# A change to a kernel

A Trainium2 kernel in Tile for eight cores. Each change is traced through the code before it is run; then its result is given, and at the end why.

## The inputs

From the reference program:

~~~python
D_MODEL = 1024
BATCH = 1
SEQ = 1024
DEPTH = 1
D_MIX = D_MODEL
HEAD_DIM = 128
GM_HEADS = 4
GM_WIDTH = GM_HEADS * HEAD_DIM
GM_CHUNK = 128
DN_HEADS = 4
DN_DK = 128
DN_DV = 128
DN_KEY = DN_HEADS * DN_DK
DN_VAL = DN_HEADS * DN_DV
DN_CHUNK = 64
CONV_W = 4
D_IN = 2 * GM_WIDTH + 2 * DN_KEY + 2 * DN_VAL + 2 * DN_HEADS
N_EXPERTS = 32
TOP_K = 4
D_FF = D_MODEL
SWIGLU_LIMIT = 7.0
SWIGLU_ALPHA = 1.702
MOE_BLOCK = 128
EPS = 1e-6
kernel_name = "hymba_gmlp_gdn_moe_layer"
_drawn_inputs = setup_float32
def setup_float32(seed: int = 0) -> dict:
    key = jax.random.key(0)
    ks = jax.random.split(key, 20)
    f32 = jnp.float32
    nrm = lambda k, shape, scale: jax.random.normal(k, shape, f32) * scale
    gain = lambda k, shape: 1.0 + 0.02 * jax.random.normal(k, shape, f32)
    dt = jnp.exp(jax.random.uniform(ks[8], (DEPTH, DN_HEADS), f32, np.log(1e-3), np.log(1e-1)))
    return {
        "x": nrm(ks[0], (BATCH, SEQ, D_MODEL), 1.0),
        "norm_mix_g": gain(ks[1], (DEPTH, D_MODEL)),
        "w_in": nrm(ks[2], (DEPTH, D_MODEL, D_IN), D_MODEL ** -0.5),
        "gm_norm_g": gain(ks[3], (DEPTH, GM_HEADS, HEAD_DIM)),
        "gm_ws": nrm(ks[4], (DEPTH, GM_HEADS, GM_CHUNK, GM_CHUNK), GM_CHUNK ** -0.5),
        "gm_bs": gain(ks[5], (DEPTH, GM_HEADS, GM_CHUNK)),
        "dn_conv_w": nrm(ks[6], (DEPTH, CONV_W, 3 * DN_KEY), CONV_W ** -0.5),
        "dn_a_log": jnp.log(jax.random.uniform(ks[7], (DEPTH, DN_HEADS), f32, 1.0, 16.0)),
        "dn_dt_bias": dt + jnp.log(-jnp.expm1(-dt)),
        "dn_norm_g": gain(ks[9], (DEPTH, DN_DV)),
        "w_out": nrm(ks[10], (DEPTH, D_MIX, D_MODEL), D_MIX ** -0.5),
        "norm_ffn_g": gain(ks[11], (DEPTH, D_MODEL)),
        "router_w": nrm(ks[12], (DEPTH, D_MODEL, N_EXPERTS), D_MODEL ** -0.5),
        "router_b": nrm(ks[13], (DEPTH, N_EXPERTS), 0.01),
        "exp_w_gu": nrm(ks[14], (DEPTH, N_EXPERTS, D_MODEL, 2 * D_FF), D_MODEL ** -0.5),
        "exp_b_gu": nrm(ks[15], (DEPTH, N_EXPERTS, 2 * D_FF), 0.01),
        "exp_w_down": nrm(ks[16], (DEPTH, N_EXPERTS, D_FF, D_MODEL), D_FF ** -0.5),
        "exp_b_down": nrm(ks[17], (DEPTH, N_EXPERTS, D_MODEL), 0.01),
        "final_norm_g": gain(ks[18], (D_MODEL,)),
    }
def setup_float32(seed=0):
    import zlib
    import numpy as np
    out = dict(_drawn_inputs(seed))
    spreads = {}
    factors = {'gm_norm_g': 2.924, 'exp_b_gu': 8.0, 'exp_b_down': 8.0, 'final_norm_g': 2.9}
    for name, (base, spread) in spreads.items():
        noise = np.random.default_rng([zlib.crc32(name.encode()), seed]).standard_normal(out[name].shape)
        drawn = base * np.exp(spread * noise) if base else spread * noise
        out[name] = __import__('jax').numpy.asarray(drawn.astype(out[name].dtype))
    for name, factor in factors.items():
        out[name] = (out[name] * factor).astype(out[name].dtype)
    return out
def setup_inputs():
    return {k: jnp.asarray(v).astype(jnp.bfloat16) for k, v in setup_float32(0).items()}
~~~

## The kernel

This version passes the check below. Parts that the changes do not touch are left out, as marked.

~~~python
import concourse.bass as bass
from concourse import mybir
from concourse.libnrt import PhysicalAddress, get_dma_mask_from_physical, logical_to_physical_core_id
F32 = mybir.dt.float32
BF = mybir.dt.bfloat16
U32 = mybir.dt.uint32
I32 = mybir.dt.int32
AF = mybir.ActivationFunctionType
OP = mybir.AluOpType
PSUM = bass.MemoryType.PSUM
GROUPS = [list(range(8))]
EPS = 1e-6
W = 256
NJ = W // 128
NEARLY = 4
NLATER = 4
TRASH = 1024
WARM = 16
def input_shard_spec():
    ax = ("core_a", "core_b", "hbm")
    return {
        "exp_w_gu": (None, ax, None, None),
        "exp_b_gu": (None, ax, None),
        "exp_w_down": (None, ax, None, None),
    }
def kernel(tc, ins, outs):
    nc = tc.nc
    out = outs[0]
    V, A, G, T, S = nc.vector, nc.scalar, nc.gpsimd, nc.tensor, nc.sync
    pid = nc.partition_id()
    head = pid // 2
    half = pid % 2
    chunk = half * 4 + head
    hn_all = nc.dram_tensor("hn_all", [1024, 1024], BF)
    partial = [nc.dram_tensor(f"partial{n}", [1024 + 256, 512], BF) for n in range(2)]
    const_cm = tc.tile_pool(name="const", bufs=1)
    const = const_cm.__enter__()
    wpool_cm = tc.tile_pool(name="wexp", bufs=4)
    wpool = wpool_cm.__enter__()
    ps_cm = tc.tile_pool(name="ps", bufs=1, space=PSUM)
    psp = ps_cm.__enter__()
    turn = [0]
    def bank(i, shape, dt=F32):
        return psp.tile(shape, dt, name=f"bank{i}", tag=f"bank{i}")
    def ps(shape, dt=F32):
        turn[0] = (turn[0] + 1) % 8
        return bank(turn[0], shape, dt)
    def cst(shape, dt, name):
        return const.tile(shape, dt, name=name, tag=name)
    tables = {"switch": None, "used": []}
    def nosync(first, then):
        tc.add_manual_dep(then.ins, first.ins.name,
                          mybir.DependencyInfo(mybir.DependencyClass.NoSync, mybir.DependencyReason.DATA),
                          reason="activation table")
    def sync(first, then):
        tc.add_manual_dep(then.ins, first.ins.name,
                          mybir.DependencyInfo(mybir.DependencyClass.Sync, mybir.DependencyReason.DATA), reason="order")
    def table(name):
        sw = A.preload_act_table_set(name)
        for u in tables["used"]:
            nosync(u, sw)
        if tables["switch"] is not None:
            nosync(tables["switch"], sw)
        tables["switch"], tables["used"] = sw, []
    def act_fn(*args, **kw):
        r_ = A.activation(*args, **kw)
        nosync(tables["switch"], r_)
        tables["used"].append(r_)
        return r_
    def rsqrt(out_, in_, n, by=None):
        G.tensor_scalar(out_, in_, n * EPS, None, OP.add)
        power(out_, out_)
        if by is not None:
            G.tensor_scalar(out_, out_, by, None, OP.mult)
    mhalf = cst([128, 4], F32, "mhalf")
    G.memset(mhalf[:], -0.5)
    def power(out_, in_):
        G.tensor_tensor(out_, in_, mhalf[:, 0:in_.shape[1]], OP.pow)
    x = ins["x"]
    w3 = ins["w_in"][0].rearrange("(k p) c -> p k c", p=128)
    S1 = tc.tile_pool(name="s1", bufs=1)
    cur = [S1.__enter__()]
    def sb(shape, dt, name, tag=None):
        return cur[0].tile(shape, dt, name=name, tag=tag or name)
    SE = tc.tile_pool(name="se", bufs=1, side="right")
    early = SE.__enter__()
    def se(shape, dt, name, tag=None):
        return early.tile(shape, dt, name=name, tag=tag or name)
    xt = se([128, 4, 1024], BF, "xt")
    rows = se([20, 128], BF, "rows")
    xh = se([4, 1024], BF, "xh")
    wab = se([128, 8, 8], BF, "wab")
    alog = sb([128, 4], BF, "alog")
    dtb = sb([128, 4], BF, "dtb")
    G.memset(xh[:], 0.0)
    for c in range(4):
        S.dma_start(xt[:, c, :], x[0, bass.ds(half * 512 + c * 128, 128), :])
    A.dma_start(rows[0:8, :], ins["norm_mix_g"][0].rearrange("(k p) -> k p", p=128))
    cwsrc = ins["dn_conv_w"][0]
    for i in (1, 0, 2):
        A.dma_start(rows[8 + 4 * i:12 + 4 * i, :], cwsrc[:, bass.ds(head * 128 + 512 * i, 128)])
    A.dma_start(xh[0:3, :], x[0, 509:512, :])
    table("natural_log_exp_and_others")
    G.dma_start(alog[:], ins["dn_a_log"][0:1, :].to_broadcast([128, 4]))
    G.dma_start(dtb[:], ins["dn_dt_bias"][0:1, :].to_broadcast([128, 4]))
    S.dma_start(wab[:], w3[:, :, 3072:3080])
    wqkv = se([128, 8, 3, 128], BF, "wqkv")
    for i in (1, 2, 0):
        S.dma_start(wqkv[:, :, i, :], w3[:, :, bass.ds(head * 128 + 1024 + 512 * i, 128)])
    wz = se([128, 8, 128], BF, "wz")
    S.dma_start(wz[:], w3[:, :, bass.ds(head * 128 + 2560, 128)])
    dng = se([128, 128], BF, "dng")
    S.dma_start(dng[:], ins["dn_norm_g"][0:1, :].to_broadcast([128, 128]))
    rows2 = se([12, 128], BF, "rows2")
    S.dma_start(rows2[0:4, :], ins["gm_bs"][0])
    S.dma_start(rows2[4:12, :], ins["norm_ffn_g"][0].rearrange("(k p) -> k p", p=128))
    wgm = se([128, 8, 1024], BF, "wgm")
    for k in range(0, 8, 4):
        S.dma_start(wgm[:, k:k + 4, :], w3[:, k:k + 4, 0:1024])
    ws = se([128, 4, 128], BF, "ws")
    S.dma_start(ws[:], ins["gm_ws"][0].rearrange("h t s -> t h s"))
    gmg = se([128, 512], BF, "gmg")
    S.dma_start(gmg[:], ins["gm_norm_g"].rearrange("o h c -> o (h c)").to_broadcast([128, 512]))
    wout = sb([128, 8, 1024], BF, "wout")
    wo3 = ins["w_out"][0].rearrange("(k p) c -> p k c", p=128)
    for k in range(0, 8, 4):
        S.dma_start(wout[:, k:k + 4, :], wo3[:, k:k + 4, :])
    xo = cst([128, 1024], BF, "xo")
    S.dma_start(xo[:], x[0, bass.ds(chunk * 128, 128), :])
    rw = cst([128, 8, 32], BF, "rw")
    S.dma_start(rw[:], ins["router_w"][0].rearrange("(k p) e -> p k e", p=128))
    rb = cst([128, 32], BF, "rb")
    S.dma_start(rb[:], ins["router_b"][0:1, :].to_broadcast([128, 32]))
    fg = cst([128, 1024], BF, "fg")
    S.dma_start(fg[:], ins["norm_ffn_g"][0:1, :].to_broadcast([128, 1024]))
# ... lines 136 to 139 left out
    fing = cst([128, 1024], BF, "fing")
    S.dma_start(fing[:], ins["final_norm_g"].rearrange("(o d) -> o d", o=1).to_broadcast([128, 1024]))
    wexp = [[None] * 3 for _ in range(4)]
    def expert_part(n):
        e, i = n // 3, n % 3
        if i < 2:
            return ins["exp_w_gu"][0, e].rearrange("(k p) c -> p k c", p=128)[:, :, i * 1024:(i + 1) * 1024]
        return ins["exp_w_down"][0, e].rearrange("(k p) c -> p k c", p=128)
    def load_expert_part(n, pool, after=None):
        wtile = pool.tile([128, 8, 1024], BF, name="wexp", tag="wexp")
        if after is not None:
            G.tensor_copy(wtile[:, 0:8:4, 0:1], after)
        for k in range(0, 8, 4):
            S.dma_start(wtile[:, k:k + 4, :], expert_part(n)[:, k:k + 4, :])
        wexp[n // 3][n % 3] = wtile
    for n in range(NEARLY):
        load_expert_part(n, wpool)
    ones_bf = cst([128, 128], BF, "ones_bf")
    V.memset(ones_bf[:], 1.0)
    lvl = sb([128, 7, 128], BF, "lvl")
    V.memset(lvl[:], -1.0)
    id_bf = cst([128, 128], BF, "id_bf")
    G.affine_select(out=id_bf[:], in_=ones_bf[:], pattern=[[-1, 128]], compare_op=OP.is_equal,
                    fill=0.0, base=0, channel_multiplier=1)
    flag = sb([128, 2], F32, "flag")
    fl_i = sb([128, 8], F32, "fl_i")
    G.iota(fl_i[:], pattern=[[1, 8]], base=0, channel_multiplier=0, allow_small_or_imprecise_dtypes=True)
    G.tensor_copy(flag[:, 0:1], fl_i[:, bass.ds(half, 1)])
    G.tensor_scalar(flag[:, 1:2], flag[:, 0:1], 32.0, None, OP.mult)
    tri = sb([128, 128], BF, "tri")
    gtx = sb([128, 128], BF, "gtx")
    ones_f = sb([128, 128], F32, "ones_f")
    id_f = cst([128, 128], F32, "id_f")
    G.affine_select(out=tri[:], in_=ones_bf[:], pattern=[[1, 128]], compare_op=OP.is_ge, fill=0.0,
                    base=0, channel_multiplier=-1)
    G.affine_select(out=gtx[:], in_=ones_bf[:], pattern=[[-1, 128]], compare_op=OP.is_ge, fill=0.0,
                    base=-1, channel_multiplier=1)
    pwarm = bank(7, [128, 512])
    for _ in range(WARM):
        T.matmul(pwarm[:], lhsT=ones_bf[:], rhs=lvl[:].rearrange("p l t -> p (l t)")[:, 0:512], start=True, stop=True)
    vecs = sb([128, 32], F32, "vecs")
    vecs_ps = bank(6, [128, 20], BF)
    T.transpose(vecs_ps[:], rows[:], id_bf[0:20, 0:20])
    V.tensor_copy(vecs[:, 0:20], vecs_ps[:])
    gmix, cw, bs, gffn = vecs[:, 0:8], vecs[:, 8:20], vecs[:, 20:24], vecs[:, 24:32]
    dg = se([128, 3, 4, 128], BF, "dg")
    def diagonals(i):
        for j in range(4):
            G.tensor_scalar(dg[:, i, j, :], id_bf[:], cw[:, 4 * i + j:4 * i + j + 1], None, OP.mult)
    ss = sb([128, 4], F32, "ss")
    sq = se([128, 2, 1024], BF, "sq")
    rr = sb([128, 4], F32, "rr")
    xT = se([128, 8, 516], BF, "xT")
    pt = [bank(i, [128, 2, 4, 128], BF) for i in range(4)]
    for c in range(4):
        if c % 2:
            V.scalar_tensor_tensor(sq[:, 1, :], xt[:, c, :], 1.0, xt[:, c, :], OP.mult, OP.mult, accum_out=ss[:, c:c + 1])
        else:
            A.activation(sq[:, 0, :], xt[:, c, :], AF.Square, accum_out=ss[:, c:c + 1])
        rsqrt(rr[:, c:c + 1], ss[:, c:c + 1], 1024)
        V.tensor_scalar(xt[:, c, :], xt[:, c, :], rr[:, c:c + 1], 32.0, OP.mult, OP.mult)
        for k in range(8):
            T.transpose(pt[k // 2][:, k % 2, c, :], xt[:, c, k * 128:(k + 1) * 128], id_bf[:])
        if c % 2:
            for k in range(8):
                to, fr = xT[:, k, c * 128 - 125:c * 128 + 131], pt[k // 2][:, k % 2, c - 1:c + 1, :].rearrange("p c t -> p (c t)")
                if k % 2:
                    A.activation(to, fr, AF.Copy, scale=gmix[:, k:k + 1])
                else:
                    V.tensor_scalar(to, fr, gmix[:, k:k + 1], None, OP.mult)
        if c == 0:
            pth = bank(6, [128, 8, 4], BF)
            for k in range(8):
                T.transpose(pth[:, k, :], xh[:, k * 128:(k + 1) * 128], id_bf[0:4, 0:4])
            hx = sb([128, 8, 4], F32, "hx")
            V.tensor_copy(hx[:], pth[:])
            hq = sb([128, 8, 4], F32, "hq")
            G.tensor_tensor(hq[:], hx[:], hx[:], OP.mult)
            hqs = sb([128, 4], F32, "hqs")
            V.tensor_reduce(out=hqs[:], in_=hq[:].rearrange("p k t -> p t k"), op=OP.add, axis=mybir.AxisListType.X)
            V.memset(ones_f[:], 1.0)
            pth2 = bank(6, [128, 4])
            T.matmul(pth2[:], lhsT=ones_f[:], rhs=hqs[:], start=True, stop=True)
            rrh = sb([128, 4], F32, "rrh")
            V.tensor_copy(rrh[:], pth2[:])
            rsqrt(rrh[:], rrh[:], 1024)
            G.tensor_scalar(rrh[:], rrh[:], flag[:, 1:2], None, OP.mult)
            G.tensor_tensor(hx[:], hx[:], gmix[:].unsqueeze(2).to_broadcast([128, 8, 4]), OP.mult)
            G.tensor_tensor(xT[:, :, 0:3], hx[:, :, 0:3], rrh[:, 0:3].unsqueeze(1).to_broadcast([128, 8, 3]), OP.mult)
            diagonals(1)
    aexp = sb([128, 4], F32, "aexp")
    act_fn(aexp[:], alog[:], AF.Exp)
    hv = sb([128, 2], F32, "hv")
    G.tensor_scalar(hv[:, 0:1], aexp[:, bass.ds(head, 1)], -1.0, None, OP.mult)
    G.tensor_copy(hv[:, 1:2], dtb[:, bass.ds(head, 1)])
    pab = bank(4, [128, 4, 8])
    for c in range(4):
        for k in range(8):
            T.matmul(pab[:, c, :], lhsT=xT[:, k, 3 + c * 128:131 + c * 128], rhs=wab[:, k, :], start=(k == 0), stop=(k == 7))
    sp = sb([128, 4], F32, "sp")
    sp2 = sb([128, 8], F32, "sp2")
# ... lines 241 to 270 left out
    dec = sb([128, 4, 128], F32, "dec")
# ... lines 272 to 288 left out
    def project(i, b0, b1):
        pp = [bank(b0, [128, 260]), bank(b1, [128, 256])]
        for h, (lo, hi) in enumerate(halves):
            for k in range(8):
                T.matmul(pp[h][:, 0:hi - lo], lhsT=wqkv[:, k, i, :], rhs=xT[:, k, lo:hi], start=(k == 0), stop=(k == 7))
            if h:
                V.tensor_copy(pre[:, i, lo:hi], pp[h][:, 0:hi - lo])
            else:
                A.activation(pre[:, i, lo:hi], pp[h][:, 0:hi - lo], AF.Copy)
    def convolve(i, pc, h):
        hs = slice(h * 256, (h + 1) * 256)
        for j in range(4):
            T.matmul(pc[:, hs], lhsT=dg[:, i, j, :], rhs=pre[:, i, h * 256 + j:h * 256 + j + 256], start=(j == 0), stop=(j == 3))
        return hs
    def squares(i, pn, h):
        hs = slice(h * 256, (h + 1) * 256)
        V.tensor_tensor(sqk[:, i, hs], act[:, i, hs], act[:, i, hs], OP.mult)
        for c in (2 * h, 2 * h + 1):
            T.matmul(pn[:, c:c + 1], lhsT=sqk[:, i, c * 128:(c + 1) * 128], rhs=ones_bf[:, 0:1], start=True, stop=True)
# ... lines 308 to 313 left out
    LT = sb([128, 4, 128], BF, "LT")
    for h in range(2):
# ... lines 316 to 319 left out
        for c in (2 * h, 2 * h + 1):
            T.matmul(pG[:, c, :], lhsT=kT[:, c * 128:(c + 1) * 128], rhs=kT[:, c * 128:(c + 1) * 128], start=True, stop=True)
        V.tensor_scalar(rden[:, c2], pn[:, c2], EPS, None, OP.add)
        V.reciprocal(dd[:, c2], rden[:, c2])
        V.tensor_tensor(dd[:, c2], dd[:, c2], beta[:, c2], OP.mult)
        for c in (2 * h, 2 * h + 1):
            V.scalar_tensor_tensor(LT[:, c, :], pG[:, c, :], dd[:, c:c + 1], dec[:, c, :], OP.mult, OP.mult)
    for li in range(7):
        s_ = 1 << li
        nb = 64 // s_
        v_ = lvl[:, li, :].rearrange("p (b f) -> p b f", f=2 * s_)
        G.affine_select(out=v_, in_=v_, pattern=[[-2 * s_, nb], [0, 2 * s_]], compare_op=OP.is_ge, fill=0.0,
                        base=-s_, channel_multiplier=1)
        G.affine_select(out=v_, in_=v_, pattern=[[2 * s_, nb], [0, 2 * s_]], compare_op=OP.is_ge, fill=0.0,
                        base=2 * s_ - 1, channel_multiplier=-1)
        G.affine_select(out=v_, in_=v_, pattern=[[0, nb], [-1, 2 * s_]], compare_op=OP.is_ge, fill=0.0,
                        base=s_ - 1, channel_multiplier=0)
    DD = [[sb([128, 2, 2, 128], BF, f"DD{g2}{i}") for i in range(2)] for g2 in range(2)]
    Tn = [sb([128, 2, 128], BF, f"Tn{g2}") for g2 in range(2)]
    idb = id_bf[:].unsqueeze(1).to_broadcast([128, 2, 128])
    for li in range(7):
        a_, b_ = li % 2, (li + 1) % 2
        for g2 in range(2):
            D, Dn = DD[g2][a_], DD[g2][b_]
            p_t = bank(g2, [128, 2, 128])
            for c in range(2):
                T.matmul(p_t[:, c, :], lhsT=LT[:, 2 * g2 + c, :], rhs=D[:, 0, c, :] if li else id_bf[:], start=True, stop=True)
            V.tensor_tensor(Tn[g2][:], p_t[:], lvl[:, li, :].unsqueeze(1).to_broadcast([128, 2, 128]), OP.mult)
            pD = bank(2 + g2, [128, 2, 2, 128])
            if li == 0:
                V.tensor_tensor(Dn[:, 0], Tn[g2][:], idb, OP.add)
            elif li < 6:
                for c in range(2):
                    T.matmul(pD[:, 0, c, :], lhsT=id_bf[:], rhs=D[:, 0, c, :], start=True, stop=False)
                    T.matmul(pD[:, 0, c, :], lhsT=D[:, 1, c, :], rhs=Tn[g2][:, c, :], start=False, stop=True)
                A.activation(Dn[:, 0], pD[:, 0], AF.Copy)
            for c in range(2):
                Dt = D[:, 1, c, :] if li else id_bf[:]
                T.matmul(pD[:, 1, c, :], lhsT=id_bf[:], rhs=Dt, start=True, stop=False)
                T.matmul(pD[:, 1, c, :], lhsT=Tn[g2][:, c, :], rhs=Dt, start=False, stop=True)
            A.activation(Dn[:, 1], pD[:, 1], AF.Copy)
    diagonals(2)
    diagonals(0)
    rk = sb([128, 4], F32, "rk")
    nk = sb([128, 4], F32, "nk")
    sc = sb([128, 8], F32, "sc")
    power(rk[:], rden[:])
    G.tensor_tensor(nk[:], rden[:], rk[:], OP.mult)
    G.tensor_tensor(sc[:, 0:4], beta[:], rk[:], OP.mult)
    G.tensor_tensor(sc[:, 4:8], rk[:], eg[:, 8:12], OP.mult)
    decm = sb([128, 4, 128], F32, "decm")
    G.tensor_tensor(decm[:], dec[:], tri[:].unsqueeze(1).to_broadcast([128, 4, 128]), OP.mult)
    rhs = sb([128, 4, 256], BF, "rhs")
    ak = sb([128, 4, 256], BF, "ak")
    pk = bank(5, [128, 4, 128], BF)
    for c in range(4):
        T.transpose(pk[:, c, :], kT[:, c * 128:(c + 1) * 128], id_bf[:])
    for c in range(4):
        V.tensor_scalar(rhs[:, c, 0:128], pk[:, c, :], eg[:, c:c + 1], None, OP.mult)
# ... lines 379 to 407 left out
    G.tensor_scalar(dngf[:], dng[:], 128.0 ** 0.5, None, OP.mult)
    G.tensor_tensor(zg[:], zg[:], dngf[:].unsqueeze(1).to_broadcast([128, 4, 128]), OP.mult)
    pnq = bank(4, [128, 4])
    for h in range(2):
# ... lines 412 to 414 left out
    V.tensor_scalar(sig[:], pnq[:], EPS, 128.0, OP.add, OP.mult)
    power(sig[:], sig[:])
    mixT = sb([128, 8, 128], BF, "mixT")
    rwf = sb([128, 8, 32], F32, "rwf")
    gst = {}
    def gmlp():
        xTo = se([128, 8, 128], BF, "xTo")
        G.tensor_copy(xTo[:], xT[:, :, bass.ds(head * 128 + 3, 128)])
        gb = se([128, 8, 512], BF, "gb", "xt")
        gu_, gv_, gsq, vn = (gb[:, i, :] for i in range(4))
        wsT = gb[:, 4, :].rearrange("p (h t) -> p h t", t=128)
        table("gelu_and_others")
        pv = bank(7, [128, 512])
        for k in range(8):
            T.matmul(pv[:], lhsT=xTo[:, k, :], rhs=wgm[:, k, 512:1024], start=(k == 0), stop=(k == 7))
        act_fn(gv_, pv[:], AF.Gelu)
        pu = bank(5, [128, 512])
        for k in range(8):
            T.matmul(pu[:], lhsT=xTo[:, k, :], rhs=wgm[:, k, 0:512], start=(k == 0), stop=(k == 7))
        act_fn(gu_, pu[:], AF.Gelu)
        gss = sb([128, 4], F32, "gss")
        G.tensor_tensor(gsq, gv_, gv_, OP.mult)
        V.tensor_reduce(out=gss[:], in_=gsq.rearrange("p (h c) -> p h c", c=128), op=OP.add, axis=mybir.AxisListType.X)
        table("exp_and_others")
        rsqrt(gss[:], gss[:], 128, 128.0 ** 0.5)
        for h in range(4):
            hs = slice(h * 128, (h + 1) * 128)
            V.scalar_tensor_tensor(vn[:, hs], gv_[:, hs], gss[:, h:h + 1], gmg[:, hs], OP.mult, OP.mult)
        vecs2_ps = bank(0, [128, 12], BF)
        T.transpose(vecs2_ps[:], rows2[:], id_bf[0:12, 0:12])
        V.tensor_copy(vecs[:, 20:32], vecs2_ps[:])
        pw = bank(4, [128, 4, 128], BF)
        for h in range(4):
            T.transpose(pw[:, h, :], ws[:, h, :], id_bf[:])
        V.tensor_tensor(wsT, pw[:], tri[:].unsqueeze(1).to_broadcast([128, 4, 128]), OP.mult)
        G.tensor_tensor(rwf[:], rw[:], gffn[:].unsqueeze(2).to_broadcast([128, 8, 32]), OP.mult)
        gst.update(gb=gb, vn=vn, wsT=wsT, gu=gu_)
# ... lines 452 to 470 left out
    wu = sb([128, 4, 256], BF, "wu")
    Q = sb([128, 4, 128], BF, "Q")
    MT = sb([128, 4, 128], BF, "MT")
# ... lines 474 to 495 left out
    R = sb([128, 4, 128], BF, "R", "LT")
# ... lines 497 to 516 left out
    for c in range(4):
        A.activation(osq[:, c, :], po[:, c, :], AF.Square, scale=sig[:, c:c + 1], accum_out=oss[:, c:c + 1])
    rsqrt(oss[:], oss[:], 128)
    G.tensor_tensor(oss[:], oss[:], sig2[:], OP.mult)
    snd = sb([128, 4, 2, 128], BF, "snd", "rhs")
    for c in range(4):
        V.scalar_tensor_tensor(snd[:, c, :, :], po[:, c, :].unsqueeze(1).to_broadcast([128, 2, 128]), oss[:, c:c + 1],
                               zg[:, c, :].unsqueeze(1).to_broadcast([128, 2, 128]), OP.mult, OP.mult)
    rcv = sb([128, 8, 128], BF, "rcv", "qd")
    with tc.collective(replica_groups=GROUPS, shared_outs=[rcv[:]], sems=1) as cc:
# ... lines 527 to 530 left out
    gmlp_tail()
    SE.__exit__(None, None, None)
    wpool2_cm = tc.tile_pool(name="wexp2", bufs=NLATER, reuse_waits="tile", side="right")
    wpool2 = wpool2_cm.__enter__()
    for n in range(NEARLY, NEARLY + NLATER - 1):
        load_expert_part(n, wpool2)
    ph1 = [bank(4 + n, [128, 512]) for n in range(2)]
    for n in range(2):
        for k in range(4):
            T.matmul(ph1[n][:], lhsT=mixT[:, k, :], rhs=wout[:, k, n * 512:(n + 1) * 512], start=(k == 0), stop=False)
    mixb = sb([128, 4, 128], BF, "mixb", "MT")
    V.tensor_copy(mixb[:].unsqueeze(2), rcv[:].rearrange("p (h a) f -> p h a f", a=2)[:, :, bass.ds(half, 1), :])
    zero = sb([128, 4, 128], BF, "zero", "wu")
    G.tensor_scalar(zero[:], mixb[:], 0.0, None, OP.mult)
    for n in range(2):
        S.dma_start(partial[n][:, :].rearrange("(c p) f -> p c f", p=128),
                    zero[:].rearrange("p h f -> p (h f)").unsqueeze(1).to_broadcast([128, 10, 512]))
    pm2 = ps([128, 4, 128], BF)
    for h in range(4):
        T.transpose(pm2[:, h, :], mixb[:, h, :], id_bf[:])
    V.tensor_copy(mixT[:, 4:8, :], pm2[:])
    h1 = cst([128, 1024], F32, "h1")
    hs2 = cst([128, 2], F32, "hs2")
    hss = cst([128, 1], F32, "hss")
    hsq = sb([128, 1024], BF, "hsq", "dec")
    hT = sb([128, 8, 128], F32, "hT", "hT")
    for n in range(2):
        for k in range(4, 8):
            T.matmul(ph1[n][:], lhsT=mixT[:, k, :], rhs=wout[:, k, n * 512:(n + 1) * 512], start=False, stop=(k == 7))
    for n in range(2):
        ns = slice(n * 512, (n + 1) * 512)
        V.tensor_tensor(h1[:, ns], ph1[n][:], xo[:, ns], OP.add)
        A.activation(hsq[:, ns], h1[:, ns], AF.Square, accum_out=hs2[:, n:n + 1])
        pht = ps([128, 4, 128])
        for k in range(4):
            T.transpose(pht[:, k, :], h1[:, (4 * n + k) * 128:(4 * n + k + 1) * 128], id_f[:])
        A.activation(hT[:, 4 * n:4 * n + 4, :], pht[:], AF.Copy)
    V.tensor_tensor(hss[:], hs2[:, 0:1], hs2[:, 1:2], OP.add)
    rsqrt(hss[:], hss[:], 1024, 32.0)
    hn = sb([128, 1024], BF, "hn", "decm")
    V.scalar_tensor_tensor(hn[:], h1[:], hss[:], fg[:], OP.mult, OP.mult)
    plg = ps([128, 32])
    for k in range(8):
        T.matmul(plg[:], lhsT=hT[:, k, :], rhs=rwf[:, k, :], start=(k == 0), stop=(k == 7))
    lg = sb([128, 32], F32, "lg")
    V.scalar_tensor_tensor(lg[:], plg[:], hss[:], rb[:], OP.mult, OP.add)
    m8 = sb([128, 8], F32, "m8")
    V.max(out=m8[:], in_=lg[:])
# ... lines 579 to 582 left out
    V.match_replace(out=rest[:], in_to_replace=m8[:], in_values=lg[:], imm_value=-3.0e38)
# ... lines 584 to 588 left out
    den = sb([128, 1], F32, "den")
    V.scalar_tensor_tensor(exm[:], ex[:], 1.0, msk[:], OP.mult, OP.mult, accum_out=den[:])
    g_all = cst([128, 8, 32], F32, "g_all")
    with tc.collective(replica_groups=GROUPS, shared_outs=[hn_all[:, :], g_all[:]], sems=2) as cc:
        r1, r2 = cc.sems
        i2 = cc.remote_dma_broadcast_einops(g_all[:], exm[:], remote_sem=r2, repeat="R p f -> S p R f")
        i1 = cc.remote_dma_broadcast_einops(hn_all[:, :], hn[:], remote_sem=r1, repeat="R p f -> S (R p) f")
        cc.wait_inc(r2, i2, acquire=[g_all[:]])
        cc.wait_inc(r1, i1, acquire=[hn_all[:, :]])
# ... lines 598 to 600 left out
    pgt = ps([32, 128])
    T.transpose(pgt[:], gate[:], id_f[:])
    gT = cst([32, 128], BF, "gT")
    A.activation(gT[:], pgt[:], AF.Copy)
    S1.__exit__(None, None, None)
    turn[0] = 7
    M0 = tc.tile_pool(name="route", bufs=1, reuse_waits="tile")
    mcur = [M0.__enter__()]
    def mb(shape, dt, name):
        return mcur[0].tile(shape, dt, name=name, tag=name)
    glx = mb([128, 8, 4], F32, "glx")
    glg = mb([128, 8, 4], F32, "glg")
    dinv = mb([128, 8], F32, "dinv")
    V.tensor_copy(glx[:], g_all[:, :, bass.ds(pid * 4, 4)])
    iow = mb([128, 128], F32, "iow")
    G.iota(iow[:], pattern=[[1, 128]], base=0, channel_multiplier=0, allow_small_or_imprecise_dtypes=True)
    iow_b = mb([128, 128], BF, "iow_b")
    G.tensor_copy(iow_b[:], iow[:])
    pio = mb([128, 1], F32, "pio")
    G.iota(pio[:], pattern=[[0, 1]], base=0, channel_multiplier=1, allow_small_or_imprecise_dtypes=True)
    pio_t = mb([128, NJ], F32, "pio_t")
    for j in range(NJ):
# ... lines 623 to 628 left out
    G.affine_select(out=ustr[:], in_=ones_bf[:], pattern=[[1, 128]], compare_op=OP.is_ge, fill=0.0,
                    base=-1, channel_multiplier=-1)
    mk = mb([128, 8, 4], BF, "mk")
    V.tensor_scalar(mk[:], glx[:], 0.0, None, OP.is_gt)
    V.tensor_reduce(out=dinv[:], in_=g_all[:], op=OP.add, axis=mybir.AxisListType.X)
# ... lines 634 to 646 left out
    RR = mb([128, 8, 4, NJ, 4], BF, "RR")
# ... lines 648 to 659 left out
    M1 = tc.tile_pool(name="moe", bufs=1, reuse_waits="tile")
    mp = M1.__enter__()
    mcur[0] = mp
    M2 = tc.tile_pool(name="moe2", bufs=2, reuse_waits="tile")
    mp2 = M2.__enter__()
    P = mb([128, 8, 4, 128], BF, "P")
    sl = mb([128, 4, NJ, 4], F32, "sl")
    idf = mb([128, 4, NJ, 2], F32, "idf")
    idx = mb([128, 4, NJ, 2], I32, "idx")
    hg = mb([128, 4, NJ], F32, "hg")
    tr = mb([128, 4, NJ], F32, "tr")
    def route(e):
        psl = ps([128, NJ, 4])
        for t in range(8):
            V.tensor_scalar(P[:, t, e, :], iow_b[:], pos[:, t, e:e + 1], None, OP.is_equal)
            T.matmul(psl[:], lhsT=P[:, t, e, :], rhs=RR[:, t, e], start=(t == 0), stop=(t == 7))
        V.tensor_copy(sl[:, e], psl[:])
        V.scalar_tensor_tensor(idf[:, e, :, 0], sl[:, e, :, 1], 128.0, sl[:, e, :, 0], OP.mult, OP.add)
        V.tensor_scalar(tr[:, e], sl[:, e, :, 2], -1.0, 1.0, OP.mult, OP.add)
        V.tensor_tensor(tr[:, e], tr[:, e], pio_t[:], OP.mult)
        V.tensor_tensor(idf[:, e, :, 1], tr[:, e], idf[:, e, :, 0], OP.add)
        V.tensor_copy(idx[:, e], idf[:, e])
        return V.tensor_scalar(hg[:, e], sl[:, e, :, 3], 1.0 / 1.702, None, OP.mult)
# ... lines 683 to 693 left out
    def gather(e):
        for j in range(NJ):
            Xg[e, j] = mp2.tile([128, 1024], BF, name="Xg", tag="Xg", bufs=4)
            G.indirect_dma_start(out=Xg[e, j][:], out_offset=None, in_=hn_all[:, :],
                                 in_offset=bass.IndirectOffsetOnAxis(ap=idx[:, e, j, 0:1].bitcast(U32), axis=0))
    def turn_in(e):
        XT[e] = mp2.tile([128, 8, W], BF, name="XT", tag="XT")
        for j in range(NJ):
            px = ps([128, 8, 128], BF)
            for k in range(8):
                T.transpose(px[:, k, :], Xg[e, j][:, k * 128:(k + 1) * 128], id_bf[:])
            V.tensor_copy(XT[e][:, 0:4, j * 128:(j + 1) * 128], px[:, 0:4, :])
            A.activation(XT[e][:, 4:8, j * 128:(j + 1) * 128], px[:, 4:8, :], AF.Copy)
    def gate_up(e, m):
        if m == 0:
# ... lines 709 to 711 left out
            HT[e] = mp2.tile([128, 8, W], BF, name="HT", tag="HT")
# ... lines 713 to 717 left out
        g_, u_, s_ = gb_[m % 3], ub_[m % 3], sb_[m % 3]
# ... lines 719 to 724 left out
    def product(e, m):
        V.tensor_tensor(HT[e][:, m, :], ub_[m % 3][:], sb_[m % 3][:], OP.mult)
    def down(e, m):
        py = ps([128, W])
        for k in range(8):
            T.matmul(sh(T, py[:], e), lhsT=wexp[e][2][:, k, m * 128:(m + 1) * 128], rhs=sh(T, HT[e][:, k, :], e),
                     start=(k == 0), stop=(k == 7))
        A.activation(sh(A, yT[:, m, :], e), sh(A, py[:], e), AF.Copy)
    def turn_out(e, n):
        for j in range(NJ):
# ... lines 735 to 737 left out
            ysb = mp2.tile([128, 512], BF, name="ysb", tag="ysb", bufs=4)
# ... lines 739 to 746 left out
    def further_rounds():
        F1 = tc.tile_pool(name="over", bufs=1)
        fp = F1.__enter__()
        F2 = tc.tile_pool(name="over2", bufs=2)
        fq = F2.__enter__()
        def fb(shape, dt, name):
            return fp.tile(shape, dt, name="o_" + name, tag=name)
# ... lines 754 to 772 left out
        XTo = mp2.tile([128, 8, 256], BF, name="XT", tag="XT")
        HTo = mp2.tile([128, 8, 256], BF, name="HT", tag="HT")
        go, uo, so = gb_[0], ub_[0], sb_[0]
        with tc.For_i(0, 4) as e:
            rounds = nc.values_load(nri[0:1, bass.ds(e, 1)], min_val=1, max_val=1024 // W)
            with tc.For_i(1, rounds) as _:
# ... lines 779 to 795 left out
                for j in range(NJ):
                    xg = fq.tile([128, 1024], BF, name="o_xg", tag="xg")
# ... lines 798 to 803 left out
                with tc.For_i(0, 8) as m:
                    pgu = ps([128, 2, W])
                    for i in range(2):
                        wt = fq.tile([128, 8, 1, 128], BF, name="o_wt", tag="wt")
# ... lines 808 to 814 left out
                with tc.For_i(0, 8) as m:
                    wt = fq.tile([128, 8, 1, 128], BF, name="o_wt", tag="wt")
                    S.dma_start(wt[:], ins["exp_w_down"][0].rearrange("e (k p) c -> p k e c", p=128)[:, :, bass.ds(e, 1), bass.ds(m * 128, 128)])
                    py = ps([128, W])
                    for k in range(8):
                        T.matmul(py[:], lhsT=wt[:, k, 0, :], rhs=HTo[:, k, 0:W], start=(k == 0), stop=(k == 7))
                    A.activation(yT[:, bass.ds(m, 1), 0:W].rearrange("p a f -> p (a f)"), py[:], AF.Copy)
                for n in range(2):
                    for j in range(NJ):
                        pt = ps([128, 4, 128], BF)
                        for k in range(4):
                            T.transpose(pt[:, k, :], yT[:, 4 * n + k, j * 128:(j + 1) * 128], id_bf[:])
                        yo = fq.tile([128, 512], BF, name="o_y", tag="y")
                        V.tensor_scalar(yo[:], pt[:].rearrange("p k f -> p (k f)"), hgo[:, j:j + 1], None, OP.mult)
                        G.indirect_dma_start(out=partial[n][:, :], out_offset=bass.IndirectOffsetOnAxis(ap=idxo[:, 1, j:j + 1].bitcast(U32), axis=0),
                                             in_=yo[:], in_offset=None, compute_op=OP.add)
        F2.__exit__(None, None, None)
        F1.__exit__(None, None, None)
    route(0)
    gather(0)
    last = route(1)
    gather(1)
    over = mb([128, 1], F32, "over")
    overi = mb([128, 1], I32, "overi")
    V.tensor_reduce(out=over[:], in_=cnt[:], op=OP.max, axis=mybir.AxisListType.X)
    nosync(last, V.tensor_copy(overi[:], over[:]))
    most = nc.values_load(overi[0:1, 0:1], min_val=0, max_val=1024)
    with tc.If(most > W):
# ... lines 843 to 847 left out
    for e in range(4):
        for m in range(8):
# ... lines 850 to 855 left out
            if e == 0 and m in (1, 3):
                route(2 + m // 2)
                if m == 1:
                    load_expert_part(NEARLY + NLATER - 1, wpool2, after=P[:, 0:2, 2, 0:1])
        for n in {0: (8, 9), 1: (10, 11)}.get(e, ()):
            load_expert_part(n, wpool)
        if e < 3:
            turn_in(e + 1)
        if e < 2:
            gather(e + 2)
        if e == 3:
            pieces = wpool.tile([128, 2, 8, 512], BF, name="pieces", tag="wexp")
            done = tc.collective(replica_groups=GROUPS, shared_outs=[pieces[:]], sems=2)
            cc = done.__enter__()
        for m in range(8):
            down(e, m)
# ... lines 872 to 883 left out
    f_all = wpool.tile([128, 8, 1024], BF, name="wexp", tag="wexp")
    V.memset(f_all[:], 0.0)
    fin = wpool.tile([128, 4096], F32, name="fin", tag="wexp")
# ... lines 887 to 939 left out
~~~

## The check

Each version is built for the chip and then run in the instruction-level simulator with its race detector on. The run must end, and the outputs must be finite and agree with the reference within bounds. A version can fail by a data race, a semaphore race, a deadlock, NaN or inf, wrong values, a read of memory that it has not written, or a refusal by the build. The simulator fills memory that was never written with NaN and refuses most reads of bytes that still belong to an earlier tile. Tile gives a tile its slot at its first write; tiles of one tag take their slots in the order in which the code first writes them, while other ready work may be reordered; a deadlock over slots is found when the kernel is built. The race detector takes semaphore waits and drains, with what follows from them, as order. Queue order serves between TensorE's matmuls and transposes, except in the row-tile case below; on another engine it does not order a compute instruction's write after an earlier compute instruction's read, whatever the distance. It also counts as data races, when nothing orders them, two engines on one PSUM bank and 32-partition quadrant, reads included; two matmuls from different row tiles of one tiling mode into one bank and quadrant; and two Pool instructions in which different Q7 cores both read or both write the same 16 partitions, the cores being counted from each operand's start partition. A wait on an engine's compute instruction covers its earlier compute instructions. Most reads of SBUF or PSUM bytes last written under another tensor's name are refused, padding included.

## Change 1, to the kernel above

~~~diff
--- before.py
+++ after.py
@@ -12,8 +12,8 @@
 EPS = 1e-6
 W = 256
 NJ = W // 128
-NEARLY = 4
-NLATER = 4
+NEARLY = 5
+NLATER = 3
 TRASH = 1024
 WARM = 16
 def input_shard_spec():
@@ -35,7 +35,7 @@
     partial = [nc.dram_tensor(f"partial{n}", [1024 + 256, 512], BF) for n in range(2)]
     const_cm = tc.tile_pool(name="const", bufs=1)
     const = const_cm.__enter__()
-    wpool_cm = tc.tile_pool(name="wexp", bufs=4)
+    wpool_cm = tc.tile_pool(name="wexp", bufs=5)
     wpool = wpool_cm.__enter__()
     ps_cm = tc.tile_pool(name="ps", bufs=1, space=PSUM)
     psp = ps_cm.__enter__()
@@ -69,19 +69,21 @@
         return r_
     def rsqrt(out_, in_, n, by=None):
         G.tensor_scalar(out_, in_, n * EPS, None, OP.add)
-        power(out_, out_)
+        r_ = power(out_, out_)
         if by is not None:
-            G.tensor_scalar(out_, out_, by, None, OP.mult)
+            r_ = G.tensor_scalar(out_, out_, by, None, OP.mult)
+        return r_
     mhalf = cst([128, 4], F32, "mhalf")
     G.memset(mhalf[:], -0.5)
     def power(out_, in_):
-        G.tensor_tensor(out_, in_, mhalf[:, 0:in_.shape[1]], OP.pow)
+        return G.tensor_tensor(out_, in_, mhalf[:, 0:in_.shape[1]], OP.pow)
     x = ins["x"]
     w3 = ins["w_in"][0].rearrange("(k p) c -> p k c", p=128)
     S1 = tc.tile_pool(name="s1", bufs=1)
     cur = [S1.__enter__()]
-    def sb(shape, dt, name, tag=None):
-        return cur[0].tile(shape, dt, name=name, tag=tag or name)
+    def sb(shape, dt, name, tag=None, pool=None):
+        return (pool or cur[0]).tile(shape, dt, name=name, tag=tag or name)
+    mixers = cur[0]
     SE = tc.tile_pool(name="se", bufs=1, side="right")
     early = SE.__enter__()
     def se(shape, dt, name, tag=None):
@@ -92,6 +94,7 @@
     wab = se([128, 8, 8], BF, "wab")
     alog = sb([128, 4], BF, "alog")
     dtb = sb([128, 4], BF, "dtb")
+    wgm = se([128, 8, 1024], BF, "wgm")
     G.memset(xh[:], 0.0)
     for c in range(4):
         S.dma_start(xt[:, c, :], x[0, bass.ds(half * 512 + c * 128, 128), :])
@@ -114,7 +117,81 @@
     rows2 = se([12, 128], BF, "rows2")
     S.dma_start(rows2[0:4, :], ins["gm_bs"][0])
     S.dma_start(rows2[4:12, :], ins["norm_ffn_g"][0].rearrange("(k p) -> k p", p=128))
-    wgm = se([128, 8, 1024], BF, "wgm")
+    ones_bf = cst([128, 128], BF, "ones_bf")
+    V.memset(ones_bf[:], 1.0)
+    lvl = sb([128, 7, 128], BF, "lvl")
+    V.memset(lvl[:], -1.0)
+    id_bf = cst([128, 128], BF, "id_bf")
+    G.affine_select(out=id_bf[:], in_=ones_bf[:], pattern=[[-1, 128]], compare_op=OP.is_equal,
+                    fill=0.0, base=0, channel_multiplier=1)
+    flag = sb([128, 2], F32, "flag")
+    fl_i = sb([128, 8], F32, "fl_i")
+    G.iota(fl_i[:], pattern=[[1, 8]], base=0, channel_multiplier=0, allow_small_or_imprecise_dtypes=True)
+    G.tensor_copy(flag[:, 0:1], fl_i[:, bass.ds(half, 1)])
+    G.tensor_scalar(flag[:, 1:2], flag[:, 0:1], 32.0, None, OP.mult)
+    tri = sb([128, 128], BF, "tri")
+    gtx = sb([128, 128], BF, "gtx")
+    ones_f = sb([128, 128], F32, "ones_f")
+    id_f = cst([128, 128], F32, "id_f")
+    G.affine_select(out=tri[:], in_=ones_bf[:], pattern=[[1, 128]], compare_op=OP.is_ge, fill=0.0,
+                    base=0, channel_multiplier=-1)
+    G.affine_select(out=gtx[:], in_=ones_bf[:], pattern=[[-1, 128]], compare_op=OP.is_ge, fill=0.0,
+                    base=-1, channel_multiplier=1)
+    pwarm = bank(7, [128, 512])
+    for _ in range(WARM):
+        T.matmul(pwarm[:], lhsT=ones_bf[:], rhs=lvl[:].rearrange("p l t -> p (l t)")[:, 0:512], start=True, stop=True)
+    vecs = sb([128, 32], F32, "vecs")
+    vecs_ps = bank(6, [128, 20], BF)
+    T.transpose(vecs_ps[:], rows[:], id_bf[0:20, 0:20])
+    V.tensor_copy(vecs[:, 0:20], vecs_ps[:])
+    gmix, cw, bs, gffn = vecs[:, 0:8], vecs[:, 8:20], vecs[:, 20:24], vecs[:, 24:32]
+    dg = se([128, 3, 4, 128], BF, "dg")
+    def diagonals(i):
+        for j in range(4):
+            d_ = G.tensor_scalar(dg[:, i, j, :], id_bf[:], cw[:, 4 * i + j:4 * i + j + 1], None, OP.mult)
+            if i != 1:
+                nosync(ready, d_)
+    ss = sb([128, 4], F32, "ss")
+    sq = wgm[:, 0:2, :]
+    rr = sb([128, 4], F32, "rr")
+    xT = se([128, 8, 516], BF, "xT")
+    pt = [bank(i, [128, 2, 4, 128], BF) for i in range(4)]
+    for c in range(4):
+        if c % 2:
+            V.scalar_tensor_tensor(sq[:, 1, :], xt[:, c, :], 1.0, xt[:, c, :], OP.mult, OP.mult, accum_out=ss[:, c:c + 1])
+        else:
+            A.activation(sq[:, 0, :], xt[:, c, :], AF.Square, accum_out=ss[:, c:c + 1])
+        ready = rsqrt(rr[:, c:c + 1], ss[:, c:c + 1], 1024)
+        V.tensor_scalar(xt[:, c, :], xt[:, c, :], rr[:, c:c + 1], 32.0, OP.mult, OP.mult)
+        for k in range(8):
+            T.transpose(pt[k // 2][:, k % 2, c, :], xt[:, c, k * 128:(k + 1) * 128], id_bf[:])
+        if c % 2:
+            for k in range(8):
+                to, fr = xT[:, k, c * 128 - 125:c * 128 + 131], pt[k // 2][:, k % 2, c - 1:c + 1, :].rearrange("p c t -> p (c t)")
+                if k % 2:
+                    A.activation(to, fr, AF.Copy, scale=gmix[:, k:k + 1])
+                else:
+                    V.tensor_scalar(to, fr, gmix[:, k:k + 1], None, OP.mult)
+        if c == 0:
+            pth = bank(6, [128, 8, 4], BF)
+            for k in range(8):
+                T.transpose(pth[:, k, :], xh[:, k * 128:(k + 1) * 128], id_bf[0:4, 0:4])
+            hx = sb([128, 8, 4], F32, "hx")
+            V.tensor_copy(hx[:], pth[:])
+            hq = sb([128, 8, 4], F32, "hq")
+            G.tensor_tensor(hq[:], hx[:], hx[:], OP.mult)
+            hqs = sb([128, 4], F32, "hqs")
+            V.tensor_reduce(out=hqs[:], in_=hq[:].rearrange("p k t -> p t k"), op=OP.add, axis=mybir.AxisListType.X)
+            V.memset(ones_f[:], 1.0)
+            pth2 = bank(6, [128, 4])
+            T.matmul(pth2[:], lhsT=ones_f[:], rhs=hqs[:], start=True, stop=True)
+            rrh = sb([128, 4], F32, "rrh")
+            V.tensor_copy(rrh[:], pth2[:])
+            rsqrt(rrh[:], rrh[:], 1024)
+            G.tensor_scalar(rrh[:], rrh[:], flag[:, 1:2], None, OP.mult)
+            G.tensor_tensor(hx[:], hx[:], gmix[:].unsqueeze(2).to_broadcast([128, 8, 4]), OP.mult)
+            G.tensor_tensor(xT[:, :, 0:3], hx[:, :, 0:3], rrh[:, 0:3].unsqueeze(1).to_broadcast([128, 8, 3]), OP.mult)
+            diagonals(1)
     for k in range(0, 8, 4):
         S.dma_start(wgm[:, k:k + 4, :], w3[:, k:k + 4, 0:1024])
     ws = se([128, 4, 128], BF, "ws")
@@ -154,79 +231,6 @@
         wexp[n // 3][n % 3] = wtile
     for n in range(NEARLY):
         load_expert_part(n, wpool)
-    ones_bf = cst([128, 128], BF, "ones_bf")
-    V.memset(ones_bf[:], 1.0)
-    lvl = sb([128, 7, 128], BF, "lvl")
-    V.memset(lvl[:], -1.0)
-    id_bf = cst([128, 128], BF, "id_bf")
-    G.affine_select(out=id_bf[:], in_=ones_bf[:], pattern=[[-1, 128]], compare_op=OP.is_equal,
-                    fill=0.0, base=0, channel_multiplier=1)
-    flag = sb([128, 2], F32, "flag")
-    fl_i = sb([128, 8], F32, "fl_i")
-    G.iota(fl_i[:], pattern=[[1, 8]], base=0, channel_multiplier=0, allow_small_or_imprecise_dtypes=True)
-    G.tensor_copy(flag[:, 0:1], fl_i[:, bass.ds(half, 1)])
-    G.tensor_scalar(flag[:, 1:2], flag[:, 0:1], 32.0, None, OP.mult)
-    tri = sb([128, 128], BF, "tri")
-    gtx = sb([128, 128], BF, "gtx")
-    ones_f = sb([128, 128], F32, "ones_f")
-    id_f = cst([128, 128], F32, "id_f")
-    G.affine_select(out=tri[:], in_=ones_bf[:], pattern=[[1, 128]], compare_op=OP.is_ge, fill=0.0,
-                    base=0, channel_multiplier=-1)
-    G.affine_select(out=gtx[:], in_=ones_bf[:], pattern=[[-1, 128]], compare_op=OP.is_ge, fill=0.0,
-                    base=-1, channel_multiplier=1)
-    pwarm = bank(7, [128, 512])
-    for _ in range(WARM):
-        T.matmul(pwarm[:], lhsT=ones_bf[:], rhs=lvl[:].rearrange("p l t -> p (l t)")[:, 0:512], start=True, stop=True)
-    vecs = sb([128, 32], F32, "vecs")
-    vecs_ps = bank(6, [128, 20], BF)
-    T.transpose(vecs_ps[:], rows[:], id_bf[0:20, 0:20])
-    V.tensor_copy(vecs[:, 0:20], vecs_ps[:])
-    gmix, cw, bs, gffn = vecs[:, 0:8], vecs[:, 8:20], vecs[:, 20:24], vecs[:, 24:32]
-    dg = se([128, 3, 4, 128], BF, "dg")
-    def diagonals(i):
-        for j in range(4):
-            G.tensor_scalar(dg[:, i, j, :], id_bf[:], cw[:, 4 * i + j:4 * i + j + 1], None, OP.mult)
-    ss = sb([128, 4], F32, "ss")
-    sq = se([128, 2, 1024], BF, "sq")
-    rr = sb([128, 4], F32, "rr")
-    xT = se([128, 8, 516], BF, "xT")
-    pt = [bank(i, [128, 2, 4, 128], BF) for i in range(4)]
-    for c in range(4):
-        if c % 2:
-            V.scalar_tensor_tensor(sq[:, 1, :], xt[:, c, :], 1.0, xt[:, c, :], OP.mult, OP.mult, accum_out=ss[:, c:c + 1])
-        else:
-            A.activation(sq[:, 0, :], xt[:, c, :], AF.Square, accum_out=ss[:, c:c + 1])
-        rsqrt(rr[:, c:c + 1], ss[:, c:c + 1], 1024)
-        V.tensor_scalar(xt[:, c, :], xt[:, c, :], rr[:, c:c + 1], 32.0, OP.mult, OP.mult)
-        for k in range(8):
-            T.transpose(pt[k // 2][:, k % 2, c, :], xt[:, c, k * 128:(k + 1) * 128], id_bf[:])
-        if c % 2:
-            for k in range(8):
-                to, fr = xT[:, k, c * 128 - 125:c * 128 + 131], pt[k // 2][:, k % 2, c - 1:c + 1, :].rearrange("p c t -> p (c t)")
-                if k % 2:
-                    A.activation(to, fr, AF.Copy, scale=gmix[:, k:k + 1])
-                else:
-                    V.tensor_scalar(to, fr, gmix[:, k:k + 1], None, OP.mult)
-        if c == 0:
-            pth = bank(6, [128, 8, 4], BF)
-            for k in range(8):
-                T.transpose(pth[:, k, :], xh[:, k * 128:(k + 1) * 128], id_bf[0:4, 0:4])
-            hx = sb([128, 8, 4], F32, "hx")
-            V.tensor_copy(hx[:], pth[:])
-            hq = sb([128, 8, 4], F32, "hq")
-            G.tensor_tensor(hq[:], hx[:], hx[:], OP.mult)
-            hqs = sb([128, 4], F32, "hqs")
-            V.tensor_reduce(out=hqs[:], in_=hq[:].rearrange("p k t -> p t k"), op=OP.add, axis=mybir.AxisListType.X)
-            V.memset(ones_f[:], 1.0)
-            pth2 = bank(6, [128, 4])
-            T.matmul(pth2[:], lhsT=ones_f[:], rhs=hqs[:], start=True, stop=True)
-            rrh = sb([128, 4], F32, "rrh")
-            V.tensor_copy(rrh[:], pth2[:])
-            rsqrt(rrh[:], rrh[:], 1024)
-            G.tensor_scalar(rrh[:], rrh[:], flag[:, 1:2], None, OP.mult)
-            G.tensor_tensor(hx[:], hx[:], gmix[:].unsqueeze(2).to_broadcast([128, 8, 4]), OP.mult)
-            G.tensor_tensor(xT[:, :, 0:3], hx[:, :, 0:3], rrh[:, 0:3].unsqueeze(1).to_broadcast([128, 8, 3]), OP.mult)
-            diagonals(1)
     aexp = sb([128, 4], F32, "aexp")
     act_fn(aexp[:], alog[:], AF.Exp)
     hv = sb([128, 2], F32, "hv")
@@ -324,12 +328,14 @@
         V.tensor_tensor(dd[:, c2], dd[:, c2], beta[:, c2], OP.mult)
         for c in (2 * h, 2 * h + 1):
             V.scalar_tensor_tensor(LT[:, c, :], pG[:, c, :], dd[:, c:c + 1], dec[:, c, :], OP.mult, OP.mult)
+    diagonals(2)
+    diagonals(0)
     for li in range(7):
         s_ = 1 << li
         nb = 64 // s_
         v_ = lvl[:, li, :].rearrange("p (b f) -> p b f", f=2 * s_)
-        G.affine_select(out=v_, in_=v_, pattern=[[-2 * s_, nb], [0, 2 * s_]], compare_op=OP.is_ge, fill=0.0,
-                        base=-s_, channel_multiplier=1)
+        nosync(ready, G.affine_select(out=v_, in_=v_, pattern=[[-2 * s_, nb], [0, 2 * s_]], compare_op=OP.is_ge, fill=0.0,
+                                      base=-s_, channel_multiplier=1))
         G.affine_select(out=v_, in_=v_, pattern=[[2 * s_, nb], [0, 2 * s_]], compare_op=OP.is_ge, fill=0.0,
                         base=2 * s_ - 1, channel_multiplier=-1)
         G.affine_select(out=v_, in_=v_, pattern=[[0, nb], [-1, 2 * s_]], compare_op=OP.is_ge, fill=0.0,
@@ -358,8 +364,6 @@
                 T.matmul(pD[:, 1, c, :], lhsT=id_bf[:], rhs=Dt, start=True, stop=False)
                 T.matmul(pD[:, 1, c, :], lhsT=Tn[g2][:, c, :], rhs=Dt, start=False, stop=True)
             A.activation(Dn[:, 1], pD[:, 1], AF.Copy)
-    diagonals(2)
-    diagonals(0)
     rk = sb([128, 4], F32, "rk")
     nk = sb([128, 4], F32, "nk")
     sc = sb([128, 8], F32, "sc")
@@ -418,9 +422,9 @@
     rwf = sb([128, 8, 32], F32, "rwf")
     gst = {}
     def gmlp():
-        xTo = se([128, 8, 128], BF, "xTo")
-        G.tensor_copy(xTo[:], xT[:, :, bass.ds(head * 128 + 3, 128)])
         gb = se([128, 8, 512], BF, "gb", "xt")
+        xTo = gb[:, 6:8, :].rearrange("p a (k t) -> p (a k) t", t=128)
+        G.tensor_copy(xTo, xT[:, :, bass.ds(head * 128 + 3, 128)])
         gu_, gv_, gsq, vn = (gb[:, i, :] for i in range(4))
         wsT = gb[:, 4, :].rearrange("p (h t) -> p h t", t=128)
         table("gelu_and_others")
@@ -532,15 +536,16 @@
     SE.__exit__(None, None, None)
     wpool2_cm = tc.tile_pool(name="wexp2", bufs=NLATER, reuse_waits="tile", side="right")
     wpool2 = wpool2_cm.__enter__()
-    for n in range(NEARLY, NEARLY + NLATER - 1):
-        load_expert_part(n, wpool2)
+    SG = tc.tile_pool(name="sg", bufs=1, reuse_waits="tile", side="right")
+    cur[0] = SG.__enter__()
     ph1 = [bank(4 + n, [128, 512]) for n in range(2)]
     for n in range(2):
         for k in range(4):
             T.matmul(ph1[n][:], lhsT=mixT[:, k, :], rhs=wout[:, k, n * 512:(n + 1) * 512], start=(k == 0), stop=False)
-    mixb = sb([128, 4, 128], BF, "mixb", "MT")
+    mixb = sb([128, 4, 128], BF, "mixb", "MT", mixers)
     V.tensor_copy(mixb[:].unsqueeze(2), rcv[:].rearrange("p (h a) f -> p h a f", a=2)[:, :, bass.ds(half, 1), :])
-    zero = sb([128, 4, 128], BF, "zero", "wu")
+    load_expert_part(NEARLY, wpool2, after=mixb[:, 0:2, 0:1])
+    zero = sb([128, 4, 128], BF, "zero", "wu", mixers)
     G.tensor_scalar(zero[:], mixb[:], 0.0, None, OP.mult)
     for n in range(2):
         S.dma_start(partial[n][:, :].rearrange("(c p) f -> p c f", p=128),
@@ -552,8 +557,8 @@
     h1 = cst([128, 1024], F32, "h1")
     hs2 = cst([128, 2], F32, "hs2")
     hss = cst([128, 1], F32, "hss")
-    hsq = sb([128, 1024], BF, "hsq", "dec")
-    hT = sb([128, 8, 128], F32, "hT", "hT")
+    hsq = sb([128, 1024], BF, "hsq", "dec", mixers)
+    hT = sb([128, 8, 128], F32, "hT")
     for n in range(2):
         for k in range(4, 8):
             T.matmul(ph1[n][:], lhsT=mixT[:, k, :], rhs=wout[:, k, n * 512:(n + 1) * 512], start=False, stop=(k == 7))
@@ -567,7 +572,7 @@
         A.activation(hT[:, 4 * n:4 * n + 4, :], pht[:], AF.Copy)
     V.tensor_tensor(hss[:], hs2[:, 0:1], hs2[:, 1:2], OP.add)
     rsqrt(hss[:], hss[:], 1024, 32.0)
-    hn = sb([128, 1024], BF, "hn", "decm")
+    hn = sb([128, 1024], BF, "hn", "decm", mixers)
     V.scalar_tensor_tensor(hn[:], h1[:], hss[:], fg[:], OP.mult, OP.mult)
     plg = ps([128, 32])
     for k in range(8):
@@ -602,6 +607,7 @@
     T.transpose(pgt[:], gate[:], id_f[:])
     gT = cst([32, 128], BF, "gT")
     A.activation(gT[:], pgt[:], AF.Copy)
+    SG.__exit__(None, None, None)
     S1.__exit__(None, None, None)
     turn[0] = 7
     M0 = tc.tile_pool(name="route", bufs=1, reuse_waits="tile")
@@ -832,6 +838,7 @@
         F1.__exit__(None, None, None)
     route(0)
     gather(0)
+    load_expert_part(NEARLY + 1, wpool2, after=hg[:, 0:1, 0:2].rearrange("p a j -> p j a"))
     last = route(1)
     gather(1)
     over = mb([128, 1], F32, "over")
@@ -856,7 +863,7 @@
             if e == 0 and m in (1, 3):
                 route(2 + m // 2)
                 if m == 1:
-                    load_expert_part(NEARLY + NLATER - 1, wpool2, after=P[:, 0:2, 2, 0:1])
+                    load_expert_part(NEARLY + 2, wpool2, after=P[:, 0:2, 2, 0:1])
         for n in {0: (8, 9), 1: (10, 11)}.get(e, ()):
             load_expert_part(n, wpool)
         if e < 3:
~~~

### Trace

**Step 1. The diff, hunk by hunk.**
(a) `NEARLY` 4→5 and `NLATER` 4→3; wpool `bufs` 4→5.
(b) `rsqrt` and `power` return their last Pool instruction.
(c) `sb` gains `pool`; `mixers` keeps S1's pool.
(d) The `wgm` tile is declared earlier.
(e) The constants, warm-up, norm and transpose block moves ahead of the wgm, ws, wout and expert loads. `sq` becomes `wgm[:, 0:2, :]`, `ready` is kept, and `diagonals(i != 1)` takes a NoSync edge.
(f) `diagonals(2)` and `diagonals(0)` move before the `lvl` loop, whose first select per level takes a NoSync edge.
(g) `xTo` becomes rows 6 and 7 of `gb` (tag "xt").
(h) The loads of parts 4 to 6 after `SE` go away. Pool `sg` (right side) takes later `sb` tiles; `mixb`, `zero`, `hsq` and `hn` stay in `mixers`.
(i) Part 5 is loaded behind `mixb`, part 6 behind `hg`, part 7 behind `P`.
(j) `SG.__exit__` precedes `S1.__exit__`.

**Step 2. Expert slots, by hand.** Does any tile wait for a slot whose reader comes later?
- wpool first writes, in code order: parts 0, 1, 2, 3, 4, 8, 9, 10, 11, `pieces`, `f_all`, `fin`.
- With five slots: 0–4 fill them; 8 follows 0, 9 follows 1, 10 follows 2, 11 follows 3, `pieces` follows 4, `f_all` follows 8, `fin` follows 9.
- Readers: expert 0 uses 0, 1, 2; expert 1 uses 3, 4, 5; expert 2 uses 6, 7, 8; expert 3 uses 9, 10, 11.
- Parts 8 and 9 are requested after the gate loop of e=0, the users of 0 and 1. At e=1, part 10 needs `down(0)` done, one iteration earlier, and part 11 needs part 3, a gate-up part whose loop has just ended.
- `pieces` comes at e=3, with part 4 last read at e=1. `f_all` needs `down(2)`; `fin` needs the gate-up of e=3. Both come after the e loop.
- wpool2 holds three slots for 5, 6 and 7 only.

Every wait points backward in the code, so no slot cycle appears here.

**Step 3. Is each part loaded before use?** Part 5 (`3*1+2`) is expert 1's down matrix, loaded before `h1`. Part 6 is loaded after `gather(0)`, before the e loop. Part 7 comes at e=0, m=1. Their readers are at e=1 and e=2. `range(NEARLY)` covers 0–4 and `(8, 9)`, `(10, 11)` the rest: all twelve, once each.

**Step 4. Operands of `after`.** The target `wtile[:, 0:8:4, 0:1]` is [128, 2, 1].
- `mixb[:, 0:2, 0:1]` is [128, 2, 1], written on the line above.
- `hg[:, 0:1, 0:2]` is [128, 1, 2], turned to [128, 2, 1]; `NJ` is 2, and `route(0)` ends by writing `hg[:, 0]`. It is fp32 into bf16 on Pool, SBUF to SBUF, all from partition 0.
- `P[:, 0:2, 2, 0:1]` is [128, 2, 1], written by `route(2)` at m=1, since 2 + 1 // 2 = 2.

Each copied element, at k=0 and k=4, is then overwritten by the DMA `wtile[:, k:k + 4, :]` of the same tile, a tracked write after write. No stray value survives.

**Step 5. `sq` inside `wgm`.** Could a square land on loaded weights? ScalarE writes row 0 at c=0 and 2, VectorE row 1 at c=1 and 3; nothing reads them. The wgm DMAs come later in the code and overwrite rows 0–3 and 4–7 entirely. Tile tracks the overlap on one tile, so the first DMA waits for both engines.

Can that wait stop the Sync queue for ever? The squares need `xt`, loaded first on Sync. The `ss`, `rr` and transpose chain needs `rows` and `xh`, loaded from the ScalarE queue, and on-chip constants. Nothing in the moved block reads `ws`, `gmg`, `wout` or an expert. The wait ends.

**Step 6. Names in the moved block.** `ones_bf`, `lvl`, `id_bf`, `flag`, `tri`, `vecs` and `dg` are all made in the block before their reads. Columns 20–31 of `vecs` are still written in `gmlp` before `gffn` is read there. `diagonals` looks up `ready` only when `i != 1`, and by then the c loop has assigned it: `rsqrt` without `by` returns `power`'s `tensor_tensor`. No None reaches `.ins`.

**Step 7. The NoSync edges.** `nosync(ready, d_)` puts a Pool instruction behind an earlier Pool instruction, c=3's power. That power needs `ss` from VectorE, which depends neither on `diagonals(0)` or `diagonals(2)` nor on the `lvl` selects. No cycle forms. `dg[:, 2]` and `dg[:, 0]` are now written earlier in the code than before, so their reads still follow. The `lvl` selects still come after the warm-up matmuls that read `lvl`, and Tile orders that write after read.

**Step 8. `xTo` in `gb`.** `gb` is [128, 8, 512]; rows 6:8 are [128, 2, 512], split into k=4 by t=128 and merged to [128, 8, 128], a contiguous merge. `gu_`, `gv_`, `gsq`, `vn` and `wsT` take rows 0–4, so rows 6 and 7 are disjoint. `gb` takes `xt`'s slot at this copy. The copy reads `xT`, which follows the transposes of `xt`; no later line reads `xt`. `gmlp_tail`, whose body is not shown, receives `gb`; any write of rows 6 or 7 there is a tracked write after the matmuls' reads.

**Step 9. Space.** Per partition:
- The printed SE tiles were xt 8192, rows 256, xh 2048, wab 128, wqkv 6144, wz 2048, dng 256, rows2 256, wgm 16384, ws 1024, gmg 1024, dg 3072, xT 8256, which is 49088, plus sq 4096 and xTo 2048: 55232. Now the printed ones take 49088.
- Old right-side peak beside S1: four expert tiles, 65536. With wpool's 65536 that is 131072.
- New, SE alive: 81920 + 49088 = 131008 from the printed tiles, and S1 has lost hT's 4096.
- New, later: 81920 + 49152 = 131072, with S1 having passed hT and small tiles to SG.

The sum is about unchanged. Hidden tiles that shared an S1 tag could add to it, and the lines 579–582, 584–588 and 598–600 are not shown. The MoE phase has 131072 for experts, as before.

**Step 10. The SG pool.** On the right side, wexp2 then SG open, and SG closes first: stack order holds. S1 is on the other side. `mixb`, `zero`, `hsq` and `hn` keep their old shared tags through `mixers`, which is still open. `hT` is written in two halves of four before its matmuls read it. The exchange's source `exm` is read by the broadcast before SG closes; a release depends on all accessors, and the pools `M0`, `M1` and `M2` that follow use `reuse_waits="tile"`. `g_all` and `hn_all`, the shared destinations, did not move.

**Step 11. Pool and PSUM neighbours.** The new Pool copies all start at partition 0, so each Q7 core keeps its own 16 partitions, the mapping that the Trainium skill gives in its GPSIMD reference. Tile supplies the data waits. Banks 0–3, 4, 6 and 7 are taken in the same order as before; no `ps()` call was added, so the bank turn is unchanged.

**Step 12. Weighing.** No printed line yields a fault. The riskiest new access is the square scratch in `wgm`; the later whole-row DMA on the same tile closes it. The remaining risk is the space taken by unseen tags and the unseen use of `gb`. The forecast is that the check is passed.

Verdict before the run: it passes the check (chance of passing: 87 in 100).

### Result

The version passed the check.

## Why change 1 passed

A near version read memory that it had not written, or went out of bounds:

~~~text
concourse.bass_interp.WorkerFailure: Worker process crashed during simulation: 3 (exit code 1), 4 (exit code 1), 6 (exit code 1), 7 (exit code 1), 8 (exit code 1)
Worker 3 raised RuntimeError: Attempt to read data for sbuf tensor idx_1209 (id: 142) accessed memory that's potentially conflicting with
- wout_295 (line 85, id: 38)
(The other workers' errors are in this exception's `raised`, and on stderr.)
~~~

From that version to this one:

~~~diff
--- before.py
+++ after.py
@@ -839,5 +839,5 @@
     route(0)
     gather(0)
-    load_expert_part(NEARLY + 1, wpool2, after=idx[:, 0:2, 0, 0:1].bitcast(F32))
+    load_expert_part(NEARLY + 1, wpool2, after=hg[:, 0:1, 0:2].rearrange("p a j -> p j a"))
     last = route(1)
     gather(1)
~~~

The easiest place to break is the new gate on part 6, `load_expert_part(NEARLY + 1, wpool2, after=...)`. It stands after `route(0)` and `gather(0)` but before `last = route(1)`, so only expert 0's routing rows exist there.

The passing operand, `hg[:, 0:1, 0:2].rearrange("p a j -> p j a")`, takes expert 0 and both values of j (`NJ` is 2). `route(0)` writes exactly these through `hg[:, e]`, so every byte read has been written under the name `hg`.

The near version passed `idx[:, 0:2, 0, 0:1].bitcast(F32)`. `idx` is `[128, 4, NJ, 2]`, so `0:2` spans experts 0 and 1. `idx[:, 1]` is written only by `V.tensor_copy(idx[:, e], idf[:, e])` in `route(1)`, one line later. The message reports a read of `idx_1209` conflicting with `wout_295`. `route(0)` had already written all of `idx[:, 0]`, so the refused bytes are expert 1's rows, lying where `wout` of the closed pool `S1` lay.

The deciding rule is the check's: most reads of bytes last written under another tensor's name are refused, and this copy's read is one of them. Both operands have shape [128, 2, 1], so shape alone does not separate them. Neither version's behaviour on a chip was run.

The trace in hindsight. The forecast was right. Step 4 decided it: it matched `hg[:, 0:1, 0:2]` to the write of `hg[:, 0]` in `route(0)`, the very condition the near version broke. Step 12 put the greatest risk in the `wgm` scratch instead; the near run shows how close the `after` operand lay. 

Step 9 could not form the whole space total, and steps 8 and 10 touched left-out lines (`gmlp_tail`, the tile `exm`). The pass settles those doubts for the build and simulator; chip behaviour is not run.

To carry over. When a tiny copy is added only to delay a load, check that every index of its source operand was written by a line before it; a slice spanning two experts needs both routed first.
